# A change to a kernel

A Trainium2 kernel in raw Bass. Each change is traced through the code before it is run; then its result is given, and at the end why.

## The inputs

From the reference program:

~~~python
D_MODEL = 1024
BATCH = 1
SEQ = 1024
DEPTH = 1
DEC_BATCH = 8
DEC_SEQ = 8
PAST_LEN = 4096
PAGE_SIZE = 128
MIX_W = D_MODEL
POOL_W = MIX_W // 2
POOL_WINDOWS = (2, 4, 8, 16)
N_POOL_GROUPS = len(POOL_WINDOWS)
POOL_GROUP_W = POOL_W // N_POOL_GROUPS
POOL_HIST = max(POOL_WINDOWS) - 1
N_HEADS = 8
V_DIM = (MIX_W - POOL_W) // N_HEADS
NOPE_DIM = 64
ROPE_DIM = 32
Q_LORA = D_MODEL // 4
KV_LORA = D_MODEL // 4
IN_W = POOL_W + Q_LORA + KV_LORA + ROPE_DIM
D_FF = 4 * D_MODEL
N_MOD = 6
ROPE_BASE = 10000.0
EPS = 1e-6
Q_BLOCK = 128
SOFTMAX_SCALE = 1.0 / math.sqrt(NOPE_DIM + ROPE_DIM)
NEG_INF = -1e30
kernel_name = "hymba_pool_mla_adaln_decode_step"
_drawn_inputs = setup_inputs
def setup_inputs(seed: int = 0) -> dict:
    key = jax.random.key(seed)
    ks = jax.random.split(key, 32)
    f32 = jnp.float32
    n_pages = PAST_LEN // PAGE_SIZE
    n_used = DEC_BATCH * n_pages
    n_phys = n_used + n_used // 4
    nrm = lambda k, shape, s: jax.random.normal(k, shape, f32) * s
    page_table = jax.random.permutation(ks[0], n_phys)[:n_used].reshape(DEC_BATCH, n_pages).astype(jnp.int32)
    return {
        "x_prompt": nrm(ks[1], (BATCH, SEQ, D_MODEL), 1.0),
        "x_sample": nrm(ks[2], (DEC_BATCH, DEC_SEQ, D_MODEL), 1.0),
        "cache_latent": nrm(ks[3], (DEPTH, n_phys, PAGE_SIZE, KV_LORA), 1.0),
        "cache_krope": nrm(ks[4], (DEPTH, n_phys, PAGE_SIZE, ROPE_DIM), 1.0),
        "state_pool": nrm(ks[5], (DEPTH, DEC_BATCH, POOL_HIST, POOL_W), 1.0),
        "page_table": page_table,
        "c_prompt": nrm(ks[6], (BATCH, D_MODEL), 1.0),
        "c_sample": nrm(ks[7], (DEC_BATCH, D_MODEL), 1.0),
        "w_mod": nrm(ks[8], (DEPTH, D_MODEL, N_MOD * D_MODEL), 0.5 * D_MODEL ** -0.5),
        "b_mod": nrm(ks[9], (DEPTH, N_MOD * D_MODEL), 0.02),
        "g_mix": 1.0 + nrm(ks[10], (DEPTH, D_MODEL), 0.05),
        "w_in": nrm(ks[11], (DEPTH, D_MODEL, IN_W), D_MODEL ** -0.5),
        "g_q": 1.0 + nrm(ks[12], (DEPTH, Q_LORA), 0.05),
        "w_uq": nrm(ks[13], (DEPTH, Q_LORA, N_HEADS, NOPE_DIM + ROPE_DIM), Q_LORA ** -0.5),
        "g_kv": 1.0 + nrm(ks[14], (DEPTH, KV_LORA), 0.05),
        "w_uk": nrm(ks[15], (DEPTH, KV_LORA, N_HEADS, NOPE_DIM), KV_LORA ** -0.5),
        "w_uv": nrm(ks[16], (DEPTH, KV_LORA, N_HEADS, V_DIM), KV_LORA ** -0.5),
        "w_pool": nrm(ks[17], (DEPTH, N_POOL_GROUPS, POOL_GROUP_W, POOL_GROUP_W), POOL_GROUP_W ** -0.5),
        "pool_scale": 1.0 + nrm(ks[18], (DEPTH, POOL_W), 0.1),
        "w_out": nrm(ks[19], (DEPTH, MIX_W, D_MODEL), MIX_W ** -0.5),
        "g_mlp": 1.0 + nrm(ks[20], (DEPTH, D_MODEL), 0.05),
        "w_up": nrm(ks[21], (DEPTH, D_MODEL, D_FF), D_MODEL ** -0.5),
        "w_down": nrm(ks[22], (DEPTH, D_FF, D_MODEL), D_FF ** -0.5),
        "g_final": 1.0 + nrm(ks[23], (D_MODEL,), 0.05),
    }
def setup_inputs(seed=0):
    import zlib
    import numpy as np
    out = dict(_drawn_inputs(seed))
    spreads = {}
    factors = {'cache_latent': 8.0,
     'cache_krope': 8.0,
     'g_q': 8.0,
     'w_uk': 2.96,
     'pool_scale': 3.03,
     'g_mlp': 2.741}
    for name, (base, spread) in spreads.items():
        noise = np.random.default_rng([zlib.crc32(name.encode()), seed]).standard_normal(out[name].shape)
        drawn = base * np.exp(spread * noise) if base else spread * noise
        out[name] = __import__('jax').numpy.asarray(drawn.astype(out[name].dtype))
    for name, factor in factors.items():
        out[name] = (out[name] * factor).astype(out[name].dtype)
    return out
~~~

## The kernel

This version passes the check below. Parts that the changes do not touch are left out, as marked.

~~~python
from contextlib import ExitStack
import concourse.bass as bass
from concourse import mybir
F32 = mybir.dt.float32
F32R = mybir.dt.float32r
I32 = mybir.dt.int32
U32 = mybir.dt.uint32
ALU = mybir.AluOpType
ACT = mybir.ActivationFunctionType
AX_X = mybir.AxisListType.X
P = 128
D = 1024
KD = D // P
TP = 1024
PT = TP // P
NB, NS = 8, 8
TS = NB * NS
T = TP + TS
TT = PT + 1
H = 8
DN, DR, DV = 64, 32, 64
DQ = DN + DR
C = 256
CC = C // P
POOL = 512
NG = 4
# ... lines 27 to 35 left out
SCALE = 1.0 / (DN + DR) ** 0.5
BLOCKS = ((0, 384), (384, 384), (768, 320))
PL = TP - BLOCKS[2][0]
# ... lines 39 to 45 stand in the diff
NPAIR = KEYS // (2 * BLK)
HALF = KEYS // 2
M_SH1, M_SC1, M_G1, M_SH2, M_SC2, M_G2 = (KD * j for j in range(6))
# ... lines 49 to 51 left out
UP_UNITS, DOWN_UNITS = 3 * FG, 3 * KD
GROUPS = FF // (FG * P)
UP_FIRST = ((0, 0), (0, 1), (1, 0), (1, 1), (2, 0), (2, 1), (0, 2), (1, 2), (2, 2), (3, 0), (3, 1), (3, 2))
# ... lines 55 to 60 stand in the diff
    return UP_FIRST if i == 0 else UP_LATER
def up_unit_at(i, f, p):
    return WO_UNITS + (UP_UNITS + DOWN_UNITS) * i + up_order(i).index((f, p))
# ... lines 64 to 73 left out
        self.eng, self.sem, self.n = eng, sem, 0
# ... lines 75 to 78 left out
def build(nc, x_p, x_s, cache_lat, cache_kr, state, table, c_p, c_s, w_mod, b_mod, g_mix, w_in, g_q, w_uq,
# ... lines 80 to 84 left out
    def sem(name):
        if name not in sems:
            sems[name] = ctx.enter_context(nc.semaphore(name))
        return sems[name]
    def arrive(eng):
        eng.drain().then_inc(sem("stage_done"), 1)
    def barrier(eng, k):
        arrive(eng)
        eng.wait_ge(sem("stage_done"), 5 * k)
    SM = 16512
    X0 = SM + 7936
    H0 = X0 + KD * T * 4
    R0 = H0 + 2 * KD * T * 4
    END = 229368
    def at(name, shape, dt, offset):
        n = 4
        for s in shape[1:]:
            n *= s
        assert offset + n <= END, (name, offset + n - END)
        return nc.alloc_sbuf_tensor_at(name, list(shape), dt, offset=offset)
# ... lines 105 to 113 left out
    ident = sm("ident", [P, P])
# ... lines 115 to 117 left out
    modT = sm("modT", [P, 48, 10])
    vecT = sm("vecT", [P, NV])
# ... lines 120 to 143 left out
    cat = at("cat", [P, KD, T], F32, H0 + KD * T * 4)
# ... lines 145 to 159 left out
    latT_hi = at("latT_hi", [P, CC, T], F32R, R0)
    latT_lo = at("latT_lo", [P, CC, T], F32R, R0 + 8704)
    cqT_hi = at("cqT_hi", [P, CC, T], F32R, R0 + 17408)
    cqT_lo = at("cqT_lo", [P, CC, T], F32R, R0 + 26112)
    v_all = at("v_all", [P, PT, H * DV], F32, R0 + 17408)
# ... lines 165 to 185 left out
    wq_raw = at("wq_raw", [P, CC, H * DQ], F32, X0 + 24192)
    krr = at("krr", [DQ, T], F32, X0 + 30336)
    pc = at("pc", [P, PADL + TP], F32, H0 + 2 * T * 4)
    pd = at("pd", [P, PADL + TP], F32, H0 + 2 * T * 4 + 4160)
    pc_s = at("pc_s", [P, NB, 23], F32, R0 + 55296)
    pd_s = at("pd_s", [P, NB, 23], F32, R0 + 56032)
# ... lines 192 to 215 stand in the diff
    qsT = at("qsT", [DQ, H * TS], F32, R0 + 89088)
    q_f = at("q_f", [P, CC, NB, 64], F32, X0)
    qr4 = at("qr4", [P, TILES, NB, 64], F32, X0 + 4096)
    s_sb = at("s_sb", [P, 2, HALF + NS], F32, X0 + 12288)
    oT = at("oT", [P, CC, H, NB, NS], F32, X0 + 28736)
    latn = at("latn", [P, CC, TS], F32, X0 + 32832)
# ... lines 222 to 247 left out
    psa = ctx.enter_context(nc.psum_tensor("psa", [P, 8 * 512], F32))
    def bank(i):
        return psa[:, 512 * i:512 * i + 512]
# ... lines 251 to 271 left out
        for b, (c0, N) in blocks():
# ... lines 273 to 280 left out
        for b, (c0, N) in blocks():
# ... lines 282 to 289 left out
        for b, (c0, N) in blocks():
# ... lines 291 to 301 left out
        for b, (c0, N) in blocks():
# ... lines 303 to 307 left out
        for b, (c0, N) in blocks():
# ... lines 309 to 311 left out
        for b, (c0, N) in blocks():
# ... lines 313 to 328 left out
    def mod_matmuls(pe, w, out, chunks=range(KD)):
        for c in chunks:
            rows = slice(32 * (c % 2), 32 * (c % 2) + 9)
            mm = pe.matmul(out[rows, :], siluT[:, c, :], w[:, c, :], start=(c < 2), stop=(c >= KD - 2))
        return mm
    def mod_turn(pe, row, out):
        for m in range(4):
            mm = pe.matmul(out[:, 9 * m:9 * m + 9], row[:, m * P:m * P + P], pick[:, :], start=True, stop=True)
        return mm
    def products(w_hi, w_lo, x_hi, x_lo):
        return ((w_hi, x_hi), (w_hi, x_lo), (w_lo, x_hi))
    @block.sync
    def _(sp):
# ... lines 342 to 351 left out
        for t in range(TT):
            if t >= 4:
                sp.wait_ge(sem("tile_turned"), 2 * (t - 3))
            src = x_p[t * P:t * P + P, :] if t < PT else x_s
            sp.dma_start(xstage[:tile_rows(t), t % 4, :], src).then_inc(sem(f"tile_dma{t % 4}"), 16)
        w_in3 = w_in.rearrange("(k p) n -> p k n", p=P)
        def load_raw(j):
            if j >= 2:
                sp.wait_ge(sem("split"), j - 1)
            if j < 4:
                dst, src = raw[:, j % 2, :].rearrange("p (k n) -> p k n", k=2), w_in3[:, 2 * j:2 * j + 2, POOL:]
            elif j < 8:
                dst = raw[:, j % 2, 0:KD * P].rearrange("p (k n) -> p k n", k=KD)
                src = w_in3[:, :, (j - 4) * P:(j - 3) * P]
            elif j == 8:
                dst, src = raw[:, 0, 0:CC * H * DV].rearrange("p (k n) -> p k n", k=CC), w_uv.rearrange("(k p) n -> p k n", p=P)
            else:
                dst, src = raw[:, 1, 0:NG * P].rearrange("p (g n) -> p g n", g=NG), w_pool.rearrange("g i o -> i g o")
            sp.dma_start(dst, src).then_inc(sem(f"raw_in{j % 2}"), 16)
# ... lines 371 to 390 left out
        sp.dma_start(lat_p.rearrange("(t p) c -> p t c", p=P), lat[:, 0:PT, :]).then_inc(sem("lat_out"), 16)
        sp.dma_start(lat_s, lat[0:TS, PT, :]).then_inc(sem("lat_out"), 16)
        sp.dma_start(kr_p.rearrange("(t p) c -> p t c", p=P), krot[:, 0:PT, :]).then_inc(sem("lat_out"), 16)
        sp.dma_start(kr_s, krot[0:TS, PT, :]).then_inc(sem("lat_out"), 16)
        for t in range(TT):
# ... lines 396 to 406 stand in the diff
        sp.wait_ge(sem("d_lo"), 3)
        head_in(0)
        sp.wait_ge(sem("hist_new"), 2)
        sp.dma_start(pool_p, hist_p[:, :]).then_inc(sem("stored"), 16)
        for b in range(NB):
            sp.dma_start(pool_s[b, HIST - NS:HIST, :], hist_s[b * NS:b * NS + NS, :]).then_inc(sem("stored"), 16)
# ... lines 413 to 431 stand in the diff
        barrier(sp, 4)
        w_out3 = w_out.rearrange("(k p) n -> p k n", p=P)
# ... lines 434 to 464 left out
        for p in range(3):
            for j, t in enumerate(TILES_OF[p]):
# ... lines 467 to 469 left out
                dst = y_p[t * P:t * P + P, :] if t < PT else y_s
                sp.dma_start(dst, yst[:tile_rows(t), y % YSLOTS, :]).then_inc(sem(f"tile_dma{y % YSLOTS}"), 16)
# ... lines 472 to 474 left out
    def _(g):
        chain = Chain(g, sem("pool_chain"))
# ... lines 477 to 480 left out
        for n in range(4):
            if n >= 2:
                g.wait_ge(sem("mod_mm"), n - 1)
            g.dma_start(wmod[:, n % 2, :, :], w_mod3[:, :, n * 512:n * 512 + 512]).then_inc(sem(f"wmod_in{n % 2}"), 16)
        def split_raw(j):
            g.wait_ge(sem(f"raw_in{j % 2}"), 16 * (j // 2 + 1))
            if j < 4:
                src = raw[:, j % 2, :].rearrange("p (k n) -> p k n", k=2)
                hi, lo = wv_hi[:, 2 * j:2 * j + 2, :], wv_lo[:, 2 * j:2 * j + 2, :]
            elif j < 9:
# ... lines 491 to 493 left out
                src, hi, lo = raw[:, j % 2, 0:n], wg_hi[:, j % 2, 0:n], wg_lo[:, j % 2, 0:n]
            else:
                g.wait_ge(sem("u_mm"), 12)
                src, hi, lo = raw[:, 1, 0:NG * P], wg_hi[:, 1, 0:NG * P], wg_lo[:, 1, 0:NG * P]
            split(hi, lo, src).then_inc(sem("split"), 1)
        g.wait_ge(sem("tile_turned"), 2 * TT)
        g.wait_ge(sem("mod_mm"), 4)
# ... lines 501 to 511 left out
        src, src_s = ue_p[:, NG - 1, :], ue_s[:, NG - 1, :, :]
        have = src, src_s
        for k in range(NG):
# ... lines 515 to 518 left out
            chain(g.tensor_tensor(a_s[:, :, first:], have[1][:, :, first:], have[1][:, :, first - s:HIST + NS - s], ALU.add))
            have = a[:, :], a_s[:, :, :]
        w = 1.0 / WINDOWS[NG - 1]
        g.tensor_tensor(pc[:, PADL:2 * PADL], have[0][:, PADL:2 * PADL], cnt[:, NG - 1, :], ALU.mult)
        g.tensor_scalar(pc[:, 2 * PADL:], have[0][:, 2 * PADL:], w, 0.0, ALU.mult, ALU.add)
# ... lines 524 to 564 stand in the diff
        def gather(b, j):
            if b >= 2:
                g.wait_ge(sem("pv5"), NPAIR * (b - 2) + j + 1)
            u = b % 2
            g.indirect_dma_start(page[:, 1 - u, 8 * j:8 * j + 8, :].rearrange("p r c -> p (r c)"), None, lat_rows,
                                 bass.IndirectOffsetOnAxis(idx[:, b, j:j + 1], 0)).then_inc(sem(f"page_in{u}{j}"), 16)
        def gather_rope(b):
            if b >= 2:
                g.wait_ge(sem("t_mm"), 5 * (NPAIR * (b - 1) - 1) + 3)
            g.indirect_dma_start(pkr[b % 2][:, :, :].rearrange("p r c -> p (r c)"), None, kr_rows,
                                 bass.IndirectOffsetOnAxis(idx[:, b, 4:5], 0)).then_inc(sem(f"pkr_in{b % 2}"), 16)
# ... lines 576 to 578 left out
        def split_wo(n):
# ... lines 580 to 583 left out
            hi, lo = wo(n)
            split(hi, lo, raw_in(n)).then_inc(sem("w_split"), 1)
        def split_up(i, f):
# ... lines 587 to 592 left out
            hi, lo = w_up_ring(i, f)
            split(hi, lo, raw_in(up_job(i, f))).then_inc(sem("w_split"), 1)
# ... lines 595 to 618 left out
    def _(pe):
# ... lines 620 to 631 left out
                pe.wait_ge(sem("mod_ev"), n - 1)
            mod_matmuls(pe, wmod[:, n % 2, :, :], bank(4 + n % 2)).then_inc(sem("mod_mm"), 1)
        def mods_turned(n):
            pe.wait_ge(sem("mod_row"), n + 1)
            mod_turn(pe, modrow[:, n % 2, :], bank(4 + n % 2)).then_inc(sem("mod_turned"), 1)
# ... lines 637 to 695 left out
        def turn_latents(t):
            n = tile_rows(t)
            pe.wait_ge(sem("u_ev"), 4 if t else 3)
            if t >= 2:
                pe.wait_ge(sem("turned_lo"), t - 1)
# ... lines 701 to 704 left out
            pe.transpose(bank(4 + 3 * (t % 2))[0:DR, 0:n], krot[:n, t, :], ident[:n, :n]).then_inc(sem("turned"), 1)
        def make_q(t):
            n = tile_rows(t)
            pe.wait_ge(sem("turned_lo"), t + 1)
# ... lines 709 to 748 left out
        for t in range(PT):
# ... lines 750 to 753 left out
            for c in range(CC):
                for q, (x, w) in enumerate(products(latT_hi, latT_lo, wh, wl)):
                    mm = pe.matmul(bank(2 + t % 2)[:, :], x[:, c, t * P:t * P + P], w[:, c, :],
                                   start=(c == 0 and q == 0), stop=(c == CC - 1 and q == 2))
# ... lines 758 to 855 stand in the diff
            for c in range(CC):
                mm = pe.transpose(bank(h // 2)[0:DN, (h % 2) * C + c * P:(h % 2) * C + c * P + P],
                                  wuk_all[:, c, h * DN:h * DN + DN], ident[:, :])
# ... lines 859 to 863 left out
        pe.transpose(bank(7)[0:64, 0:NS], mask_new[:, :], ident[0:NS, 0:NS]).then_inc(sem("mask_mm"), 1)
# ... lines 865 to 1103 left out
    def _(act):
        chain = Chain(act, sem("act_chain"))
# ... lines 1106 to 1108 left out
            act.wait_ge(sem("mod_mm"), n + 1)
            if n >= 2:
                act.wait_ge(sem("mod_turned"), n - 1)
            act.activation(modrow[0:9, n % 2, :], bank(4 + n % 2)[0:9, :], ACT.Copy)
            act.activation(modrow[32:41, n % 2, :], bank(4 + n % 2)[32:41, :], ACT.Copy).then_inc(sem("mod_row"), 1)
# ... lines 1114 to 1134 left out
        for t in range(TT):
            n = tile_rows(t)
            act.wait_ge(sem("tok_mm"), t + 1)
            for half in range(2):
                chain(act.activation(junk[:n, :], bank(2 * (t % 2) + half)[:n, 0:C], ACT.Square,
                                     accum_out=ssq[:n, t, half:half + 1]))
# ... lines 1141 to 1154 left out
        def turned_hi(t):
            n = tile_rows(t)
            tok = slice(t * P, t * P + n)
            act.wait_ge(sem("turned"), t + 1)
            pack = bank(2 + t % 2).rearrange("p (k n) -> p k n", k=4)
            act.activation(cqT_hi[:, :, tok], pack[:, 0:2, 0:n], ACT.Copy)
            act.activation(latT_hi[:, :, tok], pack[:, 2:4, 0:n], ACT.Copy)
            kr_dst = krr[DN:DQ, tok] if t < PT else krn[DN:DQ, :]
            act.activation(kr_dst, bank(4 + 3 * (t % 2))[0:DR, 0:n], ACT.Copy).then_inc(sem("turned_hi"), 1)
# ... lines 1164 to 1191 left out
        act.activation(hist_p[:, :], bank(4)[0:HIST, :], ACT.Copy).then_inc(sem("hist_new"), 1)
        pool_in_hi(3)
        for g in range(NG):
# ... lines 1195 to 1197 left out
                act.wait_ge(sem("tile_out0"), 16 * ((TT + 1) // 2))
                act.wait_ge(sem("tile_out1"), 16 * (TT // 2))
            for b, (c0, N) in blocks():
# ... lines 1201 to 1268 stand in the diff
            act.activation(wukT[:, 2 * k:2 * k + 2, :], bank(k)[0:DN, :].rearrange("p (h c) -> p h c", h=2), ACT.Copy)\
               .then_inc(sem("wukT_ev"), 1)
        act.wait_ge(sem("qsT_ev"), 1)
# ... lines 1272 to 1279 left out
        def keys_turned(n, h):
# ... lines 1281 to 1283 left out
            act.activation(kt[:, n % 2, h, 0, :], bank((4 * n + 2 * h) % 3), ACT.Copy).then_inc(sem("kt_a"), 1)
        def exponentials5(b, j):
# ... lines 1286 to 1288 left out
            rows, c0, c1 = (slice(0, P), BLK * j, BLK * j + BLK) if j < NPAIR else (slice(0, 64), HALF, HALF + NS)
            act.activation(s_sb[rows, b % 2, c0:c1], s_sb[rows, b % 2, c0:c1], ACT.Exp, bias=nmx5[rows, :], scale=SCALE,
                           accum_out=den5[rows, j:j + 1]).then_inc(sem("exp5"), 1)
        def probs_turned(b, j):
# ... lines 1293 to 1296 left out
            act.activation(pT[:, j % 2, :, :, :].rearrange("p t h q -> p (t h q)"), bank(5), ACT.Copy).then_inc(sem("p5_ev"), 1)
            if j == NPAIR - 1:
# ... lines 1299 to 1301 left out
                act.activation(pTn[:, :], bank(7)[0:NS, 64:128], ACT.Copy).then_inc(sem("pn_ev"), 1)
# ... lines 1303 to 1408 left out
    def _(v):
        chain = Chain(v, sem("dve_chain"))
        tt = v.tensor_tensor
# ... lines 1412 to 1431 left out
        def modulate(n0, src):
            rows = slice(n0, n0 + 4)
            return tt(modT[:, rows, 0:9], src[:, 0:36].rearrange("p (m n) -> p m n", m=4),
                      vecT[:, rows].unsqueeze(2).to_broadcast([P, 4, 9]), ALU.add)
        def mod_in(n):
            v.wait_ge(sem("mod_turned"), n + 1)
            modulate(4 * n, bank(4 + n % 2)).then_inc(sem("mod_ev"), 1)
# ... lines 1439 to 1451 left out
            v.wait_ge(sem("mod_ev"), 4)
# ... lines 1453 to 1474 left out
        def pool_raw(g):
# ... lines 1476 to 1496 left out
            tt(first, first, src[:, PADL:2 * PADL], ALU.subtract).then_inc(sem("d_raw"), 1)
# ... lines 1498 to 1505 left out
        def turned_lo(t):
            n = tile_rows(t)
            tok = slice(t * P, t * P + n)
            v.wait_ge(sem("turned_hi"), t + 1)
            pack = bank(2 + t % 2).rearrange("p (k n) -> p k n", k=4)
            tt(cqT_lo[:, :, tok], pack[:, 0:2, 0:n], cqT_hi[:, :, tok].bitcast(F32), ALU.subtract)
            tt(latT_lo[:, :, tok], pack[:, 2:4, 0:n], latT_hi[:, :, tok].bitcast(F32), ALU.subtract)\
                .then_inc(sem("turned_lo"), 1)
# ... lines 1514 to 1537 left out
        for t in range(PT):
            v.wait_ge(sem("v_mm"), t + 1)
# ... lines 1540 to 1617 stand in the diff
        v.memset(qr4[:, :, :, :], 0.0).then_inc(sem("qr_clear"), 1)
        tt(latn[:, :, :], latT_hi[:, :, TP:T].bitcast(F32), latT_lo[:, :, TP:T].bitcast(F32), ALU.add)
        tt(ident2[:, :], ident[:, 0:64], ident[:, 64:128], ALU.add)
# ... lines 1621 to 1641 left out
        def scores_out(n):
# ... lines 1643 to 1648 left out
            v.tensor_scalar(s_sb[:, b % 2, BLK * k:BLK * k + BLK], bank(4), 1.0, None, ALU.mult, ALU.max,
                            accum_out=mx5[:, k:k + 1]).then_inc(sem("s_ev"), 1)
        def new_out(b):
# ... lines 1652 to 1655 left out
            tt(new, bank(7)[0:64, 0:NS], mask_q[:, :], ALU.add).then_inc(sem("sn_ev"), 1)
            v.wait_ge(sem("sn_ev"), b + 1)
            chain(v.reduce_max(mx5[0:64, NPAIR:NPAIR + 1], new, axis=AX_X))
        def maximum5(b):
# ... lines 1660 to 1665 left out
            v.tensor_scalar(nmx5[64:128, :], max5[0:64, :], -SCALE, 0.0, ALU.mult, ALU.add).then_inc(sem("s_max"), 1)
        def sums5(b):
            v.wait_ge(sem("exp5"), 5 * b + 5)
            chain(v.tensor_copy(den5[0:64, NPAIR + 1:], den5[64:128, 0:NPAIR]))
            v.reduce_sum(sum5[0:64, :], den5[0:64, :], axis=AX_X).then_inc(sem("sums5"), 1)
# ... lines 1671 to 1871 left out
~~~

## The check

Each version is built for the chip and then run in the instruction-level simulator with its race detector on. The run must end, and the outputs must be finite and agree with the reference within bounds. A version can fail by a data race, a semaphore race, a deadlock, NaN or inf, wrong values, a read of memory that it has not written, or a refusal by the build. The simulator fills memory that was never written with NaN and refuses most reads of bytes that still belong to an earlier tile.

## Change 1, to the kernel above

~~~diff
--- before.py
+++ after.py
@@ -39,7 +39,7 @@
 NV = 76
 V_MIX, V_MLP, V_FIN, V_POOL = 48, 56, 64, 72
 K_ID, K_MASK, K_NEW, K_COS, K_SIN, K_CNT, K_OFF, K_ALL = 0, 128, 256, 320, 608, 896, 960, 965
-PT_BANKS = (0, 1, 3)
+NT = H * PT
 KEYS = PAGES * P
 BLK = 512
 TILES = BLK // P
@@ -55,6 +55,9 @@
 UP_LATER = tuple((f, p) for f in range(FG) for p in range(3))
 TILES_OF = ((0, 1, 2), (6, 7, 8), (3, 4, 5))
 YSLOTS = 4
+def groups_turned(i):
+    hh, t = i // PT, i % PT
+    return 12 * hh + (t + 1 if t < 4 else 2 * t - 2)
 def wo_unit_at(p, n):
     return KD * p + n
 def up_order(i):
@@ -192,24 +195,22 @@
     qst = at("qst", [P, 2, H * DQ], F32, H0 + (KD + 2) * T * 4)
     qrt = at("qrt", [P, 2, H * DR], F32, H0 + (KD + 2) * T * 4 + 6144)
     modrow = at("modrow", [41, 2, 512], F32, R0 + 94208)
-    ptb_hi = at("ptb_hi", [P, PT, 512], F32R, R0 + 33792)
-    ptb_lo = at("ptb_lo", [P, PT, 512], F32R, R0 + 50176)
-    kT_hi = at("kT_hi", [DQ, TP], F32R, R0 + 66560)
-    kT_lo = at("kT_lo", [DQ, TP], F32R, R0 + 70656)
-    qT_hi = at("qT_hi", [DQ, TP], F32R, R0 + 74752)
-    qT_lo = at("qT_lo", [DQ, TP], F32R, R0 + 78848)
-    qh = at("qh", [P, PT, DQ], F32, R0 + 82944)
-    o_lo = at("o_lo", [DV, 2, 512], F32, R0 + 86016)
-    prob = at("prob", [P, 2, TP], F32, X0)
-    vhl = at("vhl", [P, 2, PT, 2 * DV], F32R, X0 + 8192)
+    pt0 = at("pt0", [P, 4, 512], F32, R0 + 33792)
+    pt1 = at("pt1", [P, PT, 512], F32, R0 + 41984)
+    kT_hi = at("kT_hi", [DQ, 2, TP], F32R, R0 + 58368)
+    kT_lo = at("kT_lo", [DQ, 2, TP], F32R, R0 + 66560)
+    qT_hi = at("qT_hi", [DQ, 2, TP], F32R, R0 + 74752)
+    qT_lo = at("qT_lo", [DQ, 2, TP], F32R, R0 + 82944)
+    qh = at("qh", [P, PT, DQ], F32, R0 + 91136)
+    prob = at("prob", [P, 3, TP], F32, X0)
+    o_lo = at("o_lo", [DV, 2, 512], F32, X0 + 12288)
     wmod2 = at("wmod2", [P, KD, 512], F32, X0 + 16384)
     wuk_raw = at("wuk_raw", [P, CC, DN], F32, R0 + 98304)
     wuk_hi = at("wuk_hi", [P, CC, DN], F32R, R0 + 98816)
     wuk_lo = at("wuk_lo", [P, CC, DN], F32R, R0 + 99328)
-    mx = at("mx", [P, 2], F32, X0 + 34304)
-    nmx = at("nmx", [P, 2], F32, X0 + 34336)
-    den = at("den", [P, 2], F32, X0 + 34368)
-    rden = at("rden", [P, 2], F32, X0 + 34400)
+    nmx = at("nmx", [P, 4], F32, X0 + 34304)
+    den = at("den", [P, 4], F32, X0 + 34336)
+    rden = at("rden", [P, 4], F32, X0 + 34368)
     qs = at("qs", [TS, H * DQ], F32, R0 + 73728)
     wuk_all = at("wuk_all", [P, CC, H * DN], F32, R0 + 76800)
     wukT = at("wukT", [DN, H, C], F32, R0 + 80896)
@@ -396,11 +397,13 @@
             sp.wait_ge(sem("q_rotated"), t + 1)
             sp.dma_start(q_scr[t, :tile_rows(t), :], qst[:tile_rows(t), t % 2, :]).then_inc(sem(f"tile_out{t % 2}"), 16)
         def head_in(hh):
-            sp.dma_start(qh[:, :, :], q_scr[0:PT, :, bass.ds(hh * DQ, DQ)].rearrange("t p n -> p t n"))\
+            if hh >= 1:
+                sp.wait_ge(sem("q_turned"), 2 * hh)
+            sp.dma_start(qh[:, :, :], q_scr[0:PT, :, hh * DQ:hh * DQ + DQ].rearrange("t p n -> p t n"))\
               .then_inc(sem("qh_in"), 16)
-            if not (isinstance(hh, int) and hh == 0):
-                sp.wait_ge(sem("wuk_split"), hh + 1)
-            sp.dma_start(wuk_raw[:, :, :], w_uk.rearrange("(k p) n -> p k n", p=P)[:, :, bass.ds(hh * DN, DN)])\
+            if hh >= 1:
+                sp.wait_ge(sem("wuk_split"), hh)
+            sp.dma_start(wuk_raw[:, :, :], w_uk.rearrange("(k p) n -> p k n", p=P)[:, :, hh * DN:hh * DN + DN])\
               .then_inc(sem("wuk_in"), 16)
         sp.wait_ge(sem("tile_out0"), 16 * 5)
         sp.wait_ge(sem("tile_out1"), 16 * 4)
@@ -413,19 +416,15 @@
         sp.wait_ge(sem("lat_out"), 64)
         sp.wait_ge(sem("stored"), 16 * (2 + NB))
         barrier(sp, 2)
-        def heads(i, last):
-            for u in range(2):
-                hh = 2 * i + u
-                sp.wait_ge(sem("mod_mm"), hh + 4)
-                sp.dma_start(wmod2[:, :, :], w_mod.rearrange("(k p) n -> p k n", p=P)[:, :, bass.ds(2048 + hh * 512, 512)])\
-                  .then_inc(sem("wmod2_in"), 16)
-                if not (last and u):
-                    sp.wait_ge(sem("q_turned"), 2 * hh + 3)
-                    head_in(hh + 1)
+        def mods_in(hh):
+            sp.wait_ge(sem("mod_mm"), hh + 4)
+            sp.dma_start(wmod2[:, :, :], w_mod.rearrange("(k p) n -> p k n", p=P)[:, :, 2048 + hh * 512:2560 + hh * 512])\
+              .then_inc(sem("wmod2_in"), 16)
         sp.wait_ge(sem("kr_lo"), 1)
-        for i in range(H // 2 - 1):
-            heads(i, False)
-        heads(H // 2 - 1, True)
+        mods_in(0)
+        for hh in range(1, H):
+            head_in(hh)
+            mods_in(hh)
         barrier(sp, 3)
         sp.dma_start(qs[:, :], q_scr[PT, 0:TS, :]).then_inc(sem("s4_in"), 16)
         sp.dma_start(wuk_all[:, :, :], w_uk.rearrange("(k p) n -> p k n", p=P)).then_inc(sem("s4_in"), 16)
@@ -524,41 +523,21 @@
         chain(g.tensor_scalar(pc_s[:, :, HIST:], have[1][:, :, HIST:], w, 0.0, ALU.mult, ALU.add))
         g.tensor_tensor(pc[:, PADL:], pc[:, PADL:], src[:, PADL:], ALU.subtract)
         g.tensor_tensor(pc_s[:, :, HIST:], pc_s[:, :, HIST:], src_s[:, :, HIST:], ALU.subtract).then_inc(sem("split"), 1)
-        g.sem_inc(sem("wuk_split"), 1)
         def split_wuk(hh):
             g.wait_ge(sem("wuk_in"), 16 * (hh + 1))
-            if not (isinstance(hh, int) and hh == 0):
-                g.wait_ge(sem("k_mm"), 2 * hh + 1)
+            if hh >= 1:
+                g.wait_ge(sem("k_mm"), 2 * hh)
             split(wuk_hi[:, :, :], wuk_lo[:, :, :], wuk_raw[:, :, :]).then_inc(sem("wuk_split"), 1)
-        def split_v(hh, slot, q):
-            if q == 0:
-                g.wait_ge(sem("pv_mm"), 2 * hh + 2)
-            src = v_all[:, 2 * q:2 * q + 2, bass.ds(hh * DV, DV)]
-            hi, lo = vhl[:, slot, 2 * q:2 * q + 2, 0:DV], vhl[:, slot, 2 * q:2 * q + 2, DV:]
-            chain(g.tensor_copy(hi, src))
-            g.tensor_tensor(lo, src, hi.bitcast(F32), ALU.subtract).then_inc(sem("v_split"), 1)
         split_wuk(0)
         barrier(g, 2)
-        for q in range(4):
-            split_v(0, 0, q)
-        def heads(i, last):
-            for u in range(2):
-                hh = 2 * i + u
-                more = not (last and u)
-                for t in range(PT):
-                    n = (t + 1) * P
-                    g.wait_ge(sem("rden"), 8 * hh + t + 1)
-                    g.tensor_scalar(prob[:, t % 2, :n], prob[:, t % 2, :n], rden[:, t % 2:t % 2 + 1], 1.0,
-                                    ALU.mult, ALU.mult).then_inc(sem("p_ready"), 1)
-                    if t == 0 and more:
-                        split_wuk(hh + 1)
-                    if t % 2 and t < 7 and more:
-                        split_v(hh + 1, 1 - u, t // 2)
-                if more:
-                    split_v(hh + 1, 1 - u, 3)
-        for i in range(H // 2 - 1):
-            heads(i, False)
-        heads(H // 2 - 1, True)
+        for i in range(NT):
+            hh, t = i // PT, i % PT
+            n = (t + 1) * P
+            g.wait_ge(sem("rden"), i + 1)
+            g.tensor_scalar(prob[:, i % 3, :n], prob[:, i % 3, :n], rden[:, i % 4:i % 4 + 1], 1.0, ALU.mult, ALU.mult)\
+             .then_inc(sem("p_ready"), 1)
+            if t == 0 and hh + 1 < H:
+                split_wuk(hh + 1)
         barrier(g, 3)
         lat_rows = cache_lat.rearrange("n (q r) c -> (n q) (r c)", r=8)
         kr_rows = cache_kr.rearrange("n (q r) c -> (n q) (r c)", r=32)
@@ -758,98 +737,126 @@
             mm.then_inc(sem("v_mm"), 1)
         pool_map(3)
         barrier(pe, 2)
-        pe.wait_ge(sem("kr_lo"), 1)
-        pe.sem_inc(sem("q_turned"), 1)
-        pe.sem_inc(sem("k_mm"), 1)
-        pe.sem_inc(sem("pv_mm"), 4)
-        def turn_q(hh):
-            pe.wait_ge(sem("qh_in"), 16 * hh + 16)
-            pe.wait_ge(sem("exp"), 8 * hh + 1)
-            for t in range(PT):
-                mm = pe.transpose(bank(4 + t // 4)[0:DQ, (t % 4) * P:(t % 4) * P + P], qh[:, t, :], ident[:, :])
-                if t % 4 == 3:
-                    mm.then_inc(sem("q_turned"), 1)
-        def make_k(hh):
-            pe.wait_ge(sem("wuk_split"), hh + 2)
-            pe.wait_ge(sem("exp"), 8 * hh + 2)
-            for w in range(2):
-                for c in range(CC):
-                    for q, (a, x) in enumerate(products(wuk_hi, wuk_lo, latT_hi, latT_lo)):
-                        mm = pe.matmul(bank(6 + w)[0:DN, :], a[:, c, :], x[:, c, 512 * w:512 * w + 512],
-                                       start=(c == 0 and q == 0), stop=(c == CC - 1 and q == 2))
-                mm.then_inc(sem("k_mm"), 1)
-        def scores(hh, t):
-            pe.wait_ge(sem("exp"), 8 * hh + t + 1)
+        def turn_q(hh, w):
+            out = bank(3)
+            if w == 0:
+                pe.wait_ge(sem("qh_in"), 16 * hh + 16)
+            if hh == 0:
+                out = bank(3 - w)
+            elif w == 0:
+                pe.wait_ge(sem("mod_ev"), 3 + hh)
+            else:
+                pe.wait_ge(sem("q_lo"), 2 * hh + 1)
+            for t in range(4):
+                mm = pe.transpose(out[0:DQ, t * P:t * P + P], qh[:, 4 * w + t, :], ident[:, :])
+            mm.then_inc(sem("q_turned"), 1)
+        def make_k(hh, w):
+            out = bank(3)
+            if w == 0:
+                pe.wait_ge(sem("wuk_split"), hh + 1)
+            if hh == 0:
+                out = bank(w)
+            elif w == 0:
+                pe.wait_ge(sem("q_lo"), 2 * hh + 2)
+            else:
+                pe.wait_ge(sem("k_lo"), 2 * hh + 1)
+            for c in range(CC):
+                for q, (a, x) in enumerate(products(wuk_hi, wuk_lo, latT_hi, latT_lo)):
+                    mm = pe.matmul(out[0:DN, :], a[:, c, :], x[:, c, 512 * w:512 * w + 512],
+                                   start=(c == 0 and q == 0), stop=(c == CC - 1 and q == 2))
+            mm.then_inc(sem("k_mm"), 1)
+        def scores(i):
+            hh, t = i // PT, i % PT
+            u = hh % 2
+            if t == 0:
+                pe.wait_ge(sem("q_lo"), 2 * hh + 2)
+                pe.wait_ge(sem("k_lo"), 2 * hh + 2)
+            if i >= 2:
+                pe.wait_ge(sem("exp"), i - 1)
             n = (t + 1) * P
-            at0 = 2048 + 1024 * (t % 2)
+            at0 = 2048 + 1024 * (i % 2)
             for k0 in range(0, n, 512):
                 k1 = min(n, k0 + 512)
                 for q, (a, x) in enumerate(products(qT_hi, qT_lo, kT_hi, kT_lo)):
-                    pe.matmul(psa[:, at0 + k0:at0 + k1], a[:, t * P:t * P + P], x[:, k0:k1],
+                    pe.matmul(psa[:, at0 + k0:at0 + k1], a[:, u, t * P:t * P + P], x[:, u, k0:k1],
                               start=(q == 0), stop=(q == 2 and k1 < n))
             pe.matmul(psa[:, at0 + n - P:at0 + n], ident_r[:, :], mask_r[:, :], start=False, stop=True)\
               .then_inc(sem("s_mm"), 1)
-        def turn(hh, t, group):
-            pe.wait_ge(sem("p_ready"), 8 * hh + t + 1)
+        def turn(i):
+            hh, t = i // PT, i % PT
+            pe.wait_ge(sem("p_ready"), i + 1)
             for j0 in range(0, t + 1, 4):
-                pe.wait_ge(sem("pt_lo"), 12 * hh + group + 1)
-                if group == 2:
-                    pe.wait_ge(sem("o_sum"), 2 * hh + 2)
+                group = groups_turned(i) - (t + 1 - j0 + 3) // 4
+                out = bank(group % 2)
+                if group >= 2:
+                    h2, k2 = (group - 2) // 12, (group - 2) % 12
+                    if k2 < 4:
+                        pe.wait_ge(sem("pt_v"), 8 * h2 + k2 + 1)
+                    elif k2 % 2 == 0:
+                        pe.wait_ge(sem("pt_a"), 4 * h2 + (k2 - 4) // 2 + 1)
+                    else:
+                        pe.wait_ge(sem("pt_v"), 8 * h2 + 4 + (k2 - 5) // 2 + 1)
                 for j in range(j0, min(j0 + 4, t + 1)):
-                    mm = pe.transpose(bank(PT_BANKS[group % 3])[:, (j - j0) * P:(j - j0) * P + P],
-                                      prob[:, t % 2, j * P:j * P + P], ident[:, :])
+                    mm = pe.transpose(out[:, (j - j0) * P:(j - j0) * P + P], prob[:, i % 3, j * P:j * P + P], ident[:, :])
                 mm.then_inc(sem("pt_mm"), 1)
-                group += 1
-            return group
-        def values(hh, u, w, tiles):
-            pe.wait_ge(sem("pt_lo"), 12 * hh + (15 if w else 7))
-            if w == 0:
-                pe.wait_ge(sem("v_split"), 4 * hh + 4)
-                pe.wait_ge(sem("mod_row"), hh + 5)
+        def values(hh, w, tiles):
+            if tiles[0] == 0:
+                if 2 * hh + w:
+                    pe.wait_ge(sem("o_sum"), 2 * hh + w)
+                pe.wait_ge(sem("pt_v"), 8 * hh + 4 + 4 * w)
+                if w:
+                    pe.wait_ge(sem("pt_a"), 4 * hh + 4)
+            x = (pt0, pt1)[w]
             for j in tiles:
-                c0 = max(0, j - 4 * w) * P
-                for q, x in enumerate((ptb_hi, ptb_lo)):
-                    mm = pe.matmul(bank(2 + w)[:, c0:], vhl[:, u, j, :], x[:, j, c0:],
-                                   start=(j == 0 and q == 0), stop=(j == 4 * w + 3 and q == 1))
+                c0 = max(0, j - 4 * w) * P if j > 1 else 0
+                rows = slice(DV * (j % 2), DV * (j % 2) + DV)
+                mm = pe.matmul(bank(2)[rows, c0:], v_all[:, j, hh * DV:hh * DV + DV], x[:, j, c0:],
+                               start=(j < 2), stop=(j >= 4 * w + 2))
             if j == 4 * w + 3:
                 mm.then_inc(sem("pv_mm"), 1)
-        def first_scores(hh):
-            pe.wait_ge(sem("q_lo"), 2 * hh + 2)
-            pe.wait_ge(sem("k_lo"), 2 * hh + 2)
-            scores(hh, 0)
-            scores(hh, 1)
-        def heads(i, last):
-            for u in range(2):
-                hh = 2 * i + u
+        def mods(hh, chunks):
+            if chunks[0] == 0:
                 pe.wait_ge(sem("wmod2_in"), 16 * hh + 16)
-                pe.wait_ge(sem("mod_ev"), hh + 4)
-                group = 0
-                for t in range(PT):
-                    if t + 2 < PT:
-                        scores(hh, t + 2)
-                    if t < 4:
-                        mm = mod_matmuls(pe, wmod2, bank(2), (2 * t, 2 * t + 1))
-                        if t == 3:
-                            mm.then_inc(sem("mod_mm"), 1)
-                    if t == 7 and not (last and u):
-                        turn_q(hh + 1)
-                    group = turn(hh, t, group)
-                    if t == 4:
-                        values(hh, u, 0, range(4))
-                if not (last and u):
-                    make_k(hh + 1)
-                pe.wait_ge(sem("o_sum"), 2 * hh + 3)
-                mod_turn(pe, modrow[:, 0, :], bank(2)).then_inc(sem("mod_turned"), 1)
-                values(hh, u, 1, range(4))
-                if not (last and u):
-                    first_scores(hh + 1)
-                values(hh, u, 1, range(4, 8))
-        turn_q(0)
-        make_k(0)
-        first_scores(0)
-        for i in range(H // 2 - 1):
-            heads(i, False)
-        heads(H // 2 - 1, True)
+                if hh + 1 < H:
+                    pe.wait_ge(sem("k_lo"), 2 * hh + 4)
+                else:
+                    pe.wait_ge(sem("mod_ev"), 4 + hh)
+            mm = mod_matmuls(pe, wmod2, bank(3), chunks)
+            if chunks[-1] == KD - 1:
+                mm.then_inc(sem("mod_mm"), 1)
+        def mods_back(hh):
+            pe.wait_ge(sem("mod_row"), hh + 5)
+            mod_turn(pe, modrow[:, 0, :], bank(3)).then_inc(sem("mod_turned"), 1)
+        for w in range(2):
+            turn_q(0, w)
+        for w in range(2):
+            make_k(0, w)
+        pe.wait_ge(sem("kr_lo"), 1)
+        scores(0)
+        scores(1)
+        for i in range(NT):
+            hh, t = i // PT, i % PT
+            if t == 0 and hh >= 1:
+                mods_back(hh - 1)
+                values(hh - 1, 1, range(4))
+            if t == 1 and hh >= 1:
+                values(hh - 1, 1, range(4, 8))
+            if t in (1, 2) and hh + 1 < H:
+                turn_q(hh + 1, t - 1)
+            if t in (3, 4) and hh + 1 < H:
+                make_k(hh + 1, t - 3)
+            if t == 5:
+                values(hh, 0, range(4))
+                mods(hh, (0, 1))
+            if t == 6:
+                mods(hh, (2, 3, 4))
+            if t == 7:
+                mods(hh, (5, 6, 7))
+            if i + 2 < NT:
+                scores(i + 2)
+            turn(i)
+        mods_back(H - 1)
+        values(H - 1, 1, range(8))
         barrier(pe, 3)
         pe.wait_ge(sem("s4_in"), 32)
         for h in range(H):
@@ -1201,68 +1208,66 @@
                 act.activation(cat[:, g, c0:c0 + N], bank(U_BANKS[g % 2][b])[:, 0:N], ACT.Copy,
                                scale=vecT[:, V_POOL + g:V_POOL + g + 1]).then_inc(sem("pool_ev"), 1)
         barrier(act, 2)
-        act.activation(kT_hi[DN:DQ, :], krr[DN:DQ, 0:TP], ACT.Copy).then_inc(sem("kr_hi"), 1)
-        act.sem_inc(sem("exp"), 2)
-        def q_hi(hh):
-            for w in range(2):
-                act.wait_ge(sem("q_turned"), 2 * hh + w + 2)
-                act.activation(qT_hi[:, 512 * w:512 * w + 512], bank(4 + w)[0:DQ, :], ACT.Copy).then_inc(sem("q_hi"), 1)
-        def k_hi(hh):
-            for w in range(2):
-                act.wait_ge(sem("k_mm"), 2 * hh + w + 2)
-                act.activation(kT_hi[0:DN, 512 * w:512 * w + 512], bank(6 + w)[0:DN, :], ACT.Copy)\
-                   .then_inc(sem("k_hi"), 1)
-        def turned_hi(hh, t, group):
-            for j0 in range(0, t + 1, 4):
-                nb = min(j0 + 4, t + 1) - j0
-                act.wait_ge(sem("pt_mm"), 12 * hh + group + 1)
-                if t % 4 == 0 and j0 == 0:
-                    act.wait_ge(sem("pv_mm"), 2 * hh + 4 + t // 4)
-                act.activation(ptb_hi[:, j0:j0 + nb, (t % 4) * P:(t % 4) * P + P],
-                               bank(PT_BANKS[group % 3])[:, 0:nb * P].rearrange("p (k n) -> p k n", k=nb), ACT.Copy)\
-                   .then_inc(sem("pt_hi"), 1)
-                group += 1
-            return group
+        for u in range(2):
+            act.activation(kT_hi[DN:DQ, u, :], krr[DN:DQ, 0:TP], ACT.Copy).then_inc(sem("kr_hi"), 1)
+        def q_hi(hh, w):
+            act.wait_ge(sem("q_turned"), 2 * hh + w + 1)
+            if hh >= 2:
+                act.wait_ge(sem("s_mm"), PT * (hh - 1))
+            act.activation(qT_hi[:, hh % 2, 512 * w:512 * w + 512], bank(3 if hh else 3 - w)[0:DQ, :], ACT.Copy, scale=SCALE)\
+               .then_inc(sem("q_hi"), 1)
+        def k_hi(hh, w):
+            act.wait_ge(sem("k_mm"), 2 * hh + w + 1)
+            act.activation(kT_hi[0:DN, hh % 2, 512 * w:512 * w + 512], bank(3 if hh else w)[0:DN, :], ACT.Copy)\
+               .then_inc(sem("k_hi"), 1)
+        def first_four(i):
+            hh, t = i // PT, i % PT
+            if t >= 4:
+                act.wait_ge(sem("pt_mm"), groups_turned(i) - 1)
+                if t == 4 and hh >= 1:
+                    act.wait_ge(sem("pv_mm"), 2 * hh)
+                act.activation(pt1[:, 0:4, (t - 4) * P:(t - 3) * P],
+                               bank((groups_turned(i) - 2) % 2).rearrange("p (k n) -> p k n", k=4), ACT.Copy)\
+                   .then_inc(sem("pt_a"), 1)
         def out_lo(hh, w):
-            act.wait_ge(sem("pv_mm"), 2 * hh + w + 5)
-            act.wait_ge(sem("o_sum"), 2 * hh + w + 1)
-            act.activation(o_lo[:, w, :], bank(2 + w)[DV:P, :], ACT.Copy).then_inc(sem("o_lo_done"), 1)
-        def exponentials(hh, t):
+            act.wait_ge(sem("pv_mm"), 2 * hh + w + 1)
+            if 2 * hh + w >= 2:
+                act.wait_ge(sem("o_sum"), 2 * hh + w - 1)
+            act.activation(o_lo[:, w, :], bank(2)[DV:P, :], ACT.Copy).then_inc(sem("o_lo_done"), 1)
+        def exponentials(i):
+            t = i % PT
             n = (t + 1) * P
-            act.wait_ge(sem("neg"), 8 * hh + t + 1)
-            act.activation(prob[:, t % 2, 0:n], psa[:, 2048 + 1024 * (t % 2):2048 + 1024 * (t % 2) + n],
-                           ACT.Exp, bias=nmx[:, t % 2:t % 2 + 1], scale=SCALE,
-                           accum_out=den[:, t % 2:t % 2 + 1]).then_inc(sem("exp"), 1)
-        def heads(i, last):
-            for u in range(2):
-                hh = 2 * i + u
-                group = 0
-                for t in range(PT):
-                    if t >= 2:
-                        exponentials(hh, t)
-                    if t >= 1:
-                        group = turned_hi(hh, t - 1, group)
-                    if t == 4:
-                        act.wait_ge(sem("mod_mm"), hh + 5)
-                        act.activation(modrow[0:9, 0, :], bank(2)[0:9, :], ACT.Copy)
-                        act.activation(modrow[32:41, 0, :], bank(2)[32:41, :], ACT.Copy).then_inc(sem("mod_row"), 1)
-                    if t == 5:
-                        out_lo(hh, 0)
-                if not (last and u):
-                    q_hi(hh + 1)
-                turned_hi(hh, PT - 1, group)
-                if not (last and u):
-                    k_hi(hh + 1)
-                    exponentials(hh + 1, 0)
-                    exponentials(hh + 1, 1)
-                out_lo(hh, 1)
-        q_hi(0)
-        k_hi(0)
-        exponentials(0, 0)
-        exponentials(0, 1)
-        for i in range(H // 2 - 1):
-            heads(i, False)
-        heads(H // 2 - 1, True)
+            act.wait_ge(sem("neg"), i + 1)
+            if i >= 3:
+                act.wait_ge(sem("pt_mm"), groups_turned(i - 3))
+            act.activation(prob[:, i % 3, 0:n], psa[:, 2048 + 1024 * (i % 2):2048 + 1024 * (i % 2) + n], ACT.Exp,
+                           bias=nmx[:, i % 4:i % 4 + 1], accum_out=den[:, i % 4:i % 4 + 1]).then_inc(sem("exp"), 1)
+        for w in range(2):
+            q_hi(0, w)
+        for w in range(2):
+            k_hi(0, w)
+        exponentials(0)
+        exponentials(1)
+        for i in range(NT):
+            hh, t = i // PT, i % PT
+            if i >= 1:
+                first_four(i - 1)
+            if t == 1 and hh >= 1:
+                out_lo(hh - 1, 1)
+            if t in (1, 2) and hh + 1 < H:
+                q_hi(hh + 1, t - 1)
+            if t in (3, 4) and hh + 1 < H:
+                k_hi(hh + 1, t - 3)
+            if t == 5:
+                out_lo(hh, 0)
+            if t == 7:
+                act.wait_ge(sem("mod_mm"), hh + 5)
+                act.activation(modrow[0:9, 0, :], bank(3)[0:9, :], ACT.Copy)
+                act.activation(modrow[32:41, 0, :], bank(3)[32:41, :], ACT.Copy).then_inc(sem("mod_row"), 1)
+            if i + 2 < NT:
+                exponentials(i + 2)
+        first_four(NT - 1)
+        out_lo(H - 1, 1)
         barrier(act, 3)
         for k in range(4):
             act.wait_ge(sem("wukT_mm"), k + 1)
@@ -1540,78 +1545,81 @@
             v.tensor_copy(v_all[:, t, :], bank(2 + t % 2)).then_inc(sem("v_ev"), 1)
         v.memset(modrow[:, 0, :], 0.0)
         barrier(v, 2)
-        v.wait_ge(sem("kr_hi"), 1)
-        tt(kT_lo[DN:DQ, :], krr[DN:DQ, 0:TP], kT_hi[DN:DQ, :].bitcast(F32), ALU.subtract).then_inc(sem("kr_lo"), 1)
-        v.sem_inc(sem("pt_lo"), 3)
-        v.sem_inc(sem("o_sum"), 2)
-        def q_lo(hh):
-            for w in range(2):
-                cols = slice(512 * w, 512 * w + 512)
-                v.wait_ge(sem("q_hi"), 2 * hh + w + 1)
-                tt(qT_lo[:, cols], bank(4 + w)[0:DQ, :], qT_hi[:, cols].bitcast(F32), ALU.subtract).then_inc(sem("q_lo"), 1)
-        def k_lo(hh):
-            for w in range(2):
-                cols = slice(512 * w, 512 * w + 512)
-                v.wait_ge(sem("k_hi"), 2 * hh + w + 1)
-                tt(kT_lo[0:DN, cols], bank(6 + w)[0:DN, :], kT_hi[0:DN, cols].bitcast(F32), ALU.subtract)\
-                    .then_inc(sem("k_lo"), 1)
-        def turned_lo(hh, t, group):
-            for j0 in range(0, t + 1, 4):
-                nb = min(j0 + 4, t + 1) - j0
-                cols = slice((t % 4) * P, (t % 4) * P + P)
-                v.wait_ge(sem("pt_hi"), 12 * hh + group + 1)
-                tt(ptb_lo[:, j0:j0 + nb, cols],
-                   bank(PT_BANKS[group % 3])[:, 0:nb * P].rearrange("p (k n) -> p k n", k=nb),
-                   ptb_hi[:, j0:j0 + nb, cols].bitcast(F32), ALU.subtract).then_inc(sem("pt_lo"), 1)
-                group += 1
-            return group
-        def one_over_sum(hh, t):
-            v.wait_ge(sem("exp"), 8 * hh + t + 3)
-            v.reciprocal(rden[:, t % 2:t % 2 + 1], den[:, t % 2:t % 2 + 1]).then_inc(sem("rden"), 1)
-        def out_sum(hh, u, w):
+        v.memset(pt0[:, 1, 0:P], 0.0)
+        for u in range(2):
+            v.wait_ge(sem("kr_hi"), u + 1)
+            kr = tt(kT_lo[DN:DQ, u, :], krr[DN:DQ, 0:TP], kT_hi[DN:DQ, u, :].bitcast(F32), ALU.subtract)
+        kr.then_inc(sem("kr_lo"), 1)
+        def q_lo(hh, w):
+            cols = slice(512 * w, 512 * w + 512)
+            v.wait_ge(sem("q_hi"), 2 * hh + w + 1)
+            v.scalar_tensor_tensor(out=qT_lo[:, hh % 2, cols], in0=bank(3 if hh else 3 - w)[0:DQ, :], scalar=SCALE,
+                                   in1=qT_hi[:, hh % 2, cols].bitcast(F32), op0=ALU.mult, op1=ALU.subtract)\
+             .then_inc(sem("q_lo"), 1)
+        def k_lo(hh, w):
+            cols = slice(512 * w, 512 * w + 512)
+            v.wait_ge(sem("k_hi"), 2 * hh + w + 1)
+            tt(kT_lo[0:DN, hh % 2, cols], bank(3 if hh else w)[0:DN, :], kT_hi[0:DN, hh % 2, cols].bitcast(F32), ALU.subtract)\
+                .then_inc(sem("k_lo"), 1)
+        def the_rest(i):
+            hh, t = i // PT, i % PT
+            group = groups_turned(i) - 1
+            v.wait_ge(sem("pt_mm"), group + 1)
+            nb = t % 4 + 1
+            if t == 0 and hh >= 1:
+                v.wait_ge(sem("pv_mm"), 2 * hh - 1)
+            if t == 4 and hh >= 1:
+                v.wait_ge(sem("pv_mm"), 2 * hh)
+            dst = pt0[:, 0:nb, t * P:t * P + P] if t < 4 else pt1[:, 4:4 + nb, (t - 4) * P:(t - 3) * P]
+            v.tensor_copy(dst, bank(group % 2)[:, 0:nb * P].rearrange("p (k n) -> p k n", k=nb)).then_inc(sem("pt_v"), 1)
+        def one_over_sum(i):
+            v.wait_ge(sem("exp"), i + 1)
+            if i >= 4:
+                v.wait_ge(sem("p_ready"), i - 3)
+            v.reciprocal(rden[:, i % 4:i % 4 + 1], den[:, i % 4:i % 4 + 1]).then_inc(sem("rden"), 1)
+        def out_sum(hh, w):
             v.wait_ge(sem("o_lo_done"), 2 * hh + w + 1)
-            tt(cat[u * DV:u * DV + DV, 4 + hh // 2, 512 * w:512 * w + 512], bank(2 + w)[0:DV, :], o_lo[:, w, :], ALU.add)\
+            u = hh % 2
+            tt(cat[u * DV:u * DV + DV, 4 + hh // 2, 512 * w:512 * w + 512], bank(2)[0:DV, :], o_lo[:, w, :], ALU.add)\
                 .then_inc(sem("o_sum"), 1)
-        def maximum(hh, t):
-            n = (t + 1) * P
-            s = slice(t % 2, t % 2 + 1)
-            v.wait_ge(sem("s_mm"), 8 * hh + t + 1)
-            chain(v.reduce_max(mx[:, s], psa[:, 2048 + 1024 * (t % 2):2048 + 1024 * (t % 2) + n], axis=AX_X))
-            v.tensor_scalar(nmx[:, s], mx[:, s], -SCALE, 0.0, ALU.mult, ALU.add).then_inc(sem("neg"), 1)
-        def heads(i, last):
-            for u in range(2):
-                hh = 2 * i + u
-                group = 0
-                for t in range(PT):
-                    if t >= 2:
-                        maximum(hh, t)
-                    if t >= 1:
-                        one_over_sum(hh, t - 1)
-                    if t >= 2:
-                        group = turned_lo(hh, t - 2, group)
-                    if t == 6:
-                        out_sum(hh, u, 0)
-                one_over_sum(hh, PT - 1)
-                group = turned_lo(hh, PT - 2, group)
-                if not (last and u):
-                    q_lo(hh + 1)
-                turned_lo(hh, PT - 1, group)
-                if not (last and u):
-                    k_lo(hh + 1)
-                    maximum(hh + 1, 0)
-                    maximum(hh + 1, 1)
-                v.wait_ge(sem("mod_turned"), hh + 5)
-                tt(modT[:, bass.ds(16 + 4 * hh, 4), 0:9], bank(2)[:, 0:36].rearrange("p (m n) -> p m n", m=4),
-                   vecT[:, bass.ds(16 + 4 * hh, 4)].unsqueeze(2).to_broadcast([P, 4, 9]), ALU.add)\
-                    .then_inc(sem("mod_ev"), 1)
-                out_sum(hh, u, 1)
-        q_lo(0)
-        k_lo(0)
-        maximum(0, 0)
-        maximum(0, 1)
-        for i in range(H // 2 - 1):
-            heads(i, False)
-        heads(H // 2 - 1, True)
+        def mods_in(hh):
+            v.wait_ge(sem("mod_turned"), hh + 5)
+            modulate(16 + 4 * hh, bank(3)).then_inc(sem("mod_ev"), 1)
+        def maximum(i):
+            n = (i % PT + 1) * P
+            v.wait_ge(sem("s_mm"), i + 1)
+            if i >= 4:
+                v.wait_ge(sem("exp"), i - 3)
+            v.reduce_max(nmx[:, i % 4:i % 4 + 1], psa[:, 2048 + 1024 * (i % 2):2048 + 1024 * (i % 2) + n], axis=AX_X, negate=True)\
+             .then_inc(sem("neg"), 1)
+        for w in range(2):
+            q_lo(0, w)
+        for w in range(2):
+            k_lo(0, w)
+        maximum(0)
+        maximum(1)
+        one_over_sum(0)
+        for i in range(NT):
+            hh, t = i // PT, i % PT
+            if i >= 1:
+                the_rest(i - 1)
+            if t == 0 and hh >= 1:
+                mods_in(hh - 1)
+            if t == 1 and hh >= 1:
+                out_sum(hh - 1, 1)
+            if t in (1, 2) and hh + 1 < H:
+                q_lo(hh + 1, t - 1)
+            if t in (3, 4) and hh + 1 < H:
+                k_lo(hh + 1, t - 3)
+            if t == 5:
+                out_sum(hh, 0)
+            if i + 1 < NT:
+                one_over_sum(i + 1)
+            if i + 2 < NT:
+                maximum(i + 2)
+        the_rest(NT - 1)
+        mods_in(H - 1)
+        out_sum(H - 1, 1)
         barrier(v, 3)
         v.wait_ge(sem("qsT_mm"), 1)
         v.tensor_copy(qsT[:, :], bank(4)[0:DQ, :]).then_inc(sem("qsT_ev"), 1)
~~~

### Trace

1. Hunks in order.
 - Constants: `PT_BANKS` goes, `NT = 64` and `groups_turned` come.
 - Buffers: `pt0`, `pt1`, two-slot `kT_*`/`qT_*`, `qh`, three-slot `prob`, `o_lo`, four-column `nmx`/`den`/`rden`; `mx`, `vhl` and `ptb_*` go.
 - Sync queue: `head_in` waits and `mods_in`.
 - GpSimd: no value split; normalises `prob[:, i % 3]`.
 - PE: PT turns in banks 0/1, values in bank 2, q/k/mods in bank 3, scores in 4-7.
 - ACT: `first_four`, `q_hi` scaled, `out_lo`.
 - DVE: `the_rest`, `q_lo`, negated maximum, `out_sum`. All preset `sem_inc` lines go.

2. Space. From R0: `pt0` 33792+8192=41984; `pt1` +16384=58368; `kT_hi` to 66560, `kT_lo` to 74752, `qT_hi` to 82944, `qT_lo` to 91136; `qh` +3072=94208, where `modrow` begins. It ends at 98304, where `wuk_raw` begins. From X0: `prob` to 12288, `o_lo` to 16384, `wmod2` to 32768, statistics 34304 to 34384, below 34816. Nothing overlaps among these.

3. `krr` spans X0+30336 to 34432 in its first TP columns, under `wmod2` and the statistics. Can either be overwritten early? The sync queue waits `kr_lo` 1 before `mods_in(0)`, and PE waits it before `scores(0)`, on which every statistic depends. `kr_lo` rises on the second DVE subtract only; VectorE is strict FIFO (the Trainium skill's PSUM page), so the first is behind it. Closed.

4. `head_in(0)` runs before barrier 2 and now writes R0+91136..94208 after `d_lo` 3. Does an earlier tenant live there? The declarations of `raw`, `wg_*` and `wv_*` are left out, so this stays open without a finding.

5. Removed presets, by count.
 - `wuk_split`: `split_wuk(0)` gives 1; `make_k(0,0)` waits 1; `head_in(1)` waits 1 before reusing `wuk_raw`; `make_k(7,0)` waits 8.
 - `k_mm`: `split_wuk(hh)` waits 2hh, all earlier heads' k products.
 - `q_turned`: `head_in(hh)` waits 2hh, so `qh` is read out before reload.
 - `mod_mm`, `mod_row`, `mod_turned` and `mod_ev` start at 4 from the first four turns: `mods_in(0)` waits 4, ACT waits hh+5, `mods_back(hh)` waits hh+5. All agree.
 Of the reused DMA semaphores, `qh_in`, `wuk_in` and `wmod2_in` each have their previous DMA consumed before the next issue, so no intermediate count can satisfy a wait on them.

6. `groups_turned` within a head for t=0..7: 1,2,3,4,6,8,10,12. In `turn` at t=4, j0=0 gives 6-(8//4)=4 and j0=4 gives 6-1=5; at t=7 it gives 10 and 11. Banks alternate 0,1. Reuse waits on group-2: k2=3 → `pt_v` 8h+4; k2=4 → `pt_a` 4h+1; k2=5 → `pt_v` 8h+5; k2=10 → `pt_a` 4h+4; k2=11 → `pt_v` 8h+8. The producers match: `the_rest` increments once per tile, `first_four` once per tile from t=4. Groups 0 and 1 in head 0 follow `k_lo` 2, waited in `scores(0)`, so banks 0/1 no longer hold k.

7. `pt0`/`pt1` contents. `the_rest` at t=2 writes blocks 0-2, columns 256-383. At t=6, `first_four` writes `pt1` blocks 0-3 and `the_rest` blocks 4-6, columns 256-383. Does `values` read an unwritten patch? For w=0, j=1 has c0=0 and reads `pt0[:, 1, 0:128]`, which only `v.memset(pt0[:, 1, 0:P], 0.0)` writes; no later copy touches it, since t=0 has nb=1. j=2 starts at 256, j=3 at 384. For w=1, j=5 starts at 128 and j=7 at 384. All read areas are written.

8. Reuse of those buffers. `the_rest` at t=0 waits `pv_mm` 2hh-1, i.e. `values(hh-1,0)` done. At t=4 both `first_four` and `the_rest` wait 2hh, `values(hh-1,1)` done. For head 1 these are 1 and 2.

9. Accumulation in bank 2. Even j goes to rows 0-63, odd j to 64-127, with `start=(j < 2)`, columns 0-511 for both first matmuls. The Trainium skill's PSUM page bounds the cleared zone by bank and written quadrants, so j=1's start leaves the even sums alone. The same closes `mod_matmuls` with rows 0-8 and 32-40 of bank 3. Different column tiles may share a bank; row tiles are not split, as K=128. Reuse of bank 2 waits `o_sum` 2hh+w; `out_sum` comes after `o_lo_done`, so both readers are finished. For `values(0,0)` the earlier q in bank 2 was read before `q_lo` 2.

10. Bank 3 chain in head hh: `mods_back(hh-1)` → `mod_ev` 4+hh, awaited by `turn_q(hh+1,0)` as 3+(hh+1); q half 1 waits `q_lo` 2h'+1; k half 0 waits `q_lo` 2h'+2; k half 1 waits `k_lo` 2h'+1; mods wait `k_lo` 2hh+4, or in the last head `mod_ev` 11. `mods_back` writes after ACT's `mod_row`. No two engines meet there.

11. Score banks and statistics. `scores(i)` waits `exp` i-1, so tile i-2 is consumed. `prob` slot i%3 waits `pt_mm` through tile i-3. `nmx` waits `exp` i-3; `rden` waits `p_ready` i-3. For `den`, `exponentials(i)` waits `neg` i+1, and `maximum(i)` follows `one_over_sum(i-1)` on the FIFO queue. `qT` slot waits `s_mm` 8(hh-1): head 2 waits 8, head 0's tiles. `k_hi` comes later on the same queue and inherits that; DVE lows follow the highs. Closed.

12. Deadlock, head boundary i=8. PE: `mods_back(0)` needs `mod_row` 5, issued by ACT at i=7 after PE's `mod_mm` 5, already ahead. `values(0,1)` needs `the_rest(7)` and `first_four(7)`, first in DVE's and ACT's trip 8. `scores(10)` needs `exp` 9, emitted in ACT's trip 6. `turn(8)` needs `rden` 9 from DVE's trip 7. At i=9 DVE's `out_sum(0,1)` needs `out_lo`, needing the second half of `values`, which PE issues before `turn_q(2,0)`. The sync queue reaches `head_in(2)` after `mod_mm` 5, while g's `split_wuk(2)` at i=8 needs only that and `k_mm` 4. A middle trip i=5: PE's `values(0,0)` needs `pt_v` 4 from DVE's trip 4; `mods` needs `k_lo` 4 from the same trip. Last: `values(7,1)` needs `pt_v` 64, `pt_a` 32, `o_sum` 15, none behind it. No cycle.

13. Arithmetic and operands. q is scaled in both halves: hi by `scale=SCALE`, lo by q·SCALE−hi. Exp then takes bias −max with unit scale, consistent. The mask is now unscaled, larger in magnitude by 1/SCALE than before. `scalar_tensor_tensor` has one PSUM tensor input, legal. `values` uses F32 on both sides. PSUM operands never reach GpSimd. `reduce_max(..., negate=True)` rests on a builder argument whose definition is not printed.

14. Weighing: no fault follows from the printed lines. The riskiest new access is `values` reading `pt0[:, 1, 0:128]`, closed by the memset; next is the bank-3 rotation, closed by `mod_ev` 3+hh. The unclosed place is the early `qh` load in step 4. The forecast is a pass.

Verdict before the run: it passes the check (chance of passing: 81 in 100).

### Result

The version passed the check. It also gave the right result on a Trainium2 chip.

## Why change 1 passed

A near version failed with a data race:

~~~text
RaceCondition: Single-core race (core 0)
WRITE(wmod2_134) without proper synchronization with prior op READ(krr_117) which is Activation instruction #164, but this WRITE is only synchronized with Activation instructions through #163. The current op is SDMA packets on HWDGE queue of SP (qSPDynamicHW) engines 0,1,2,3,4,5,6,7,8,9,10,11,12,13,14,15 (#63 on engine 0).
Prior Instruction I-11895 : ACT Activation wait:S[stage_done]>=10 out=[dt.float32r@kT_hi_127_set+131072:[[2048, 32], [1, 1024]]] in=[dt.float32@krr_117_set+69632:[[1088, 32], [1, 1024]], 0, 1, 0] func=ActivationFunctionType.Copy  update:S[kr_hi]++1
[cut]
~~~

From that version to this one:

~~~diff
--- before.py
+++ after.py
@@ -421,4 +421,5 @@
             sp.dma_start(wmod2[:, :, :], w_mod.rearrange("(k p) n -> p k n", p=P)[:, :, 2048 + hh * 512:2560 + hh * 512])\
               .then_inc(sem("wmod2_in"), 16)
+        sp.wait_ge(sem("kr_lo"), 1)
         mods_in(0)
         for hh in range(1, H):
~~~

`krr` is the place where the near version broke. It starts at X0+30336, and its 1024 prompt columns end at X0+34432. `wmod2` covers X0+16384 to X0+32768, so the two share 2432 bytes per partition. After barrier 2 ACT copies `krr` into both `kT_hi` slots, and DVE subtracts from `krr` twice.

`sp.wait_ge(sem("kr_lo"), 1)` before `mods_in(0)` covers all four reads. Each DVE subtract first waits `kr_hi` at `u + 1`, so both ACT copies are complete. `kr_lo` is raised by the second subtract alone, behind the first on the same queue.

The near version lacks only that wait. Its message names the `wmod2` DMA write against ACT's read of `krr`. The output offset 131072 = 64 × 2048 marks the first copy, slot 0. That ACT instruction waits only on `stage_done`, so barrier 2 does not place its completion before the DMA. The wait `mod_mm` at 4 in `mods_in(0)` is met by earlier modulation work and says nothing about `krr`.

The deciding rule comes from the code and the message: a DMA that reuses bytes which other engines read needs a wait reached only after their last readers complete.

The trace in hindsight. The forecast was right. Step 3 decided it: it found `krr` under `wmod2` and the statistics, and closed the DMA's reuse with `kr_lo`. It spelled out only the DVE side; the ACT copies, the first of which the message names, are covered through the `kr_hi` waits.

Step 4, the early `qh` load, rested on left-out declarations, and step 13 on the unprinted meaning of `negate=True`. The simulator pass settles both there, and the correct result on the chip supports both for that run.

To carry over. When a buffer filled by DMA overlays one that other engines still read after a barrier, check that the DMA's queue waits on a semaphore raised only after the last of those reads on every engine. The barrier in front of the reads does not order them before the DMA.
